# A change to a kernel

A Trainium2 kernel in raw Bass. Each change is traced through the code before it is run; then its result is given, and at the end why.

## The inputs

From the reference program:

~~~python
D_MODEL = 1024
BATCH = 1
SEQ = 256
DEPTH = 4
N_MIXERS = 3
EPS = 1e-6
N_NORMS = 6
D_FF = 2816
CONV_W = 3
ATT_HEADS = 16
ATT_HD = 64
DILATION_PAIRS = ((128, 1), (512, 4), (2048, 16))
N_GROUPS = len(DILATION_PAIRS)
ATT_BLOCK = 128
ROPE_THETA = 500000.0
ROT_DIM = ATT_HD // 4
ML_HEADS = 4
ML_DQK = 128
ML_DV = D_MODEL // ML_HEADS
ML_CHUNK = 64
ML_PROJ = 2 * ML_HEADS * ML_DQK + 2 * ML_HEADS * ML_DV + 2 * ML_HEADS
N_CONV_LAYERS = (DEPTH + 2) // 3
N_ATTN_LAYERS = (DEPTH + 1) // 3
N_MLSTM_LAYERS = DEPTH // 3
kernel_name = "hybrid_conv_dilattn_mlstm_macaron"
_drawn_inputs = setup_inputs
def setup_inputs(seed: int = 0) -> dict:
    key = jax.random.key(seed)
    ks = jax.random.split(key, 18)
    D = D_MODEL
    def w(k, shape, fan_in):
        return jax.random.normal(k, shape, jnp.float32) * fan_in ** -0.5
    return {
        "x": jax.random.normal(ks[0], (BATCH, SEQ, D), jnp.float32),
        "norm_g": 1.0 + 0.05 * jax.random.normal(ks[1], (DEPTH, N_NORMS, D), jnp.float32),
        "ffn1_wg": w(ks[2], (DEPTH, D, D_FF), D),
        "ffn1_wu": w(ks[3], (DEPTH, D, D_FF), D),
        "ffn1_wd": w(ks[4], (DEPTH, D_FF, D), D_FF),
        "ffn2_wg": w(ks[5], (DEPTH, D, D_FF), D),
        "ffn2_wu": w(ks[6], (DEPTH, D, D_FF), D),
        "ffn2_wd": w(ks[7], (DEPTH, D_FF, D), D_FF),
        "conv_w_in": w(ks[8], (N_CONV_LAYERS, D, 3 * D), D),
        "conv_k": w(ks[9], (N_CONV_LAYERS, CONV_W, D), CONV_W),
        "conv_w_out": w(ks[10], (N_CONV_LAYERS, D, D), D),
        "attn_w_in": w(ks[11], (N_ATTN_LAYERS, D, N_GROUPS * 3 * ATT_HEADS * ATT_HD), D),
        "attn_w_out": w(ks[12], (N_ATTN_LAYERS, ATT_HEADS * ATT_HD, D), ATT_HEADS * ATT_HD),
        "mlstm_w_in": w(ks[13], (N_MLSTM_LAYERS, D, ML_PROJ), D),
        "mlstm_b_i": 0.01 * jax.random.normal(ks[14], (N_MLSTM_LAYERS, ML_HEADS), jnp.float32),
        "mlstm_b_f": jnp.linspace(3.0, 6.0, ML_HEADS, dtype=jnp.float32)[None, :]
                     + 0.01 * jax.random.normal(ks[15], (N_MLSTM_LAYERS, ML_HEADS), jnp.float32),
        "mlstm_w_out": w(ks[16], (N_MLSTM_LAYERS, ML_HEADS * ML_DV, D), ML_HEADS * ML_DV),
    }
def setup_inputs(seed=0):
    import zlib
    import numpy as np
    out = dict(_drawn_inputs(seed))
    spreads = {}
    factors = {'mlstm_b_i': 56.402}
    for name, (base, spread) in spreads.items():
        noise = np.random.default_rng([zlib.crc32(name.encode()), seed]).standard_normal(out[name].shape)
        drawn = base * np.exp(spread * noise) if base else spread * noise
        out[name] = __import__('jax').numpy.asarray(drawn.astype(out[name].dtype))
    for name, factor in factors.items():
        out[name] = (out[name] * factor).astype(out[name].dtype)
    return out
~~~

## The kernel

This version passes the check below. Parts that the changes do not touch are left out, as marked.

~~~python
from contextlib import ExitStack
import concourse.bass as bass
from concourse import mybir
F32 = mybir.dt.float32
F32R = mybir.dt.float32r
ALU = mybir.AluOpType
ACT = mybir.ActivationFunctionType
P = 128
D = 1024
SEQ = 256
TILES = SEQ // P
DEPTH = 4
D_FF = 2816
EPS = 1e-6
KD = D // P
CHUNK = 256
CHUNKS = D_FF // CHUNK
# ... lines 18 to 24 stand in the diff
PIECE = 2048
RAW = 3
RING = 6
CONV_W = 3
CONV_STEPS = D // 256
# ... lines 30 to 32 left out
ROT = HD // 4
# ... lines 34 to 39 left out
DQK = 128
# ... lines 41 to 49 left out
X_SHIFT = {"ffn": 0, "conv": 0, "att": 0, "ml": 32}
FFN_PIECES = 3 * CHUNKS
# ... lines 52 to 55 left out
LAYER_KINDS = ("conv", "att", "ml", "conv")
KINDS = [k for mixer in LAYER_KINDS for k in ("ffn", mixer, "ffn")]
# ... lines 58 to 60 left out
SUBLAYERS = len(KINDS)
QK = 2 * NG
ML_ORDER = (8, 9, 10, 0, 1, 2, 3, 4, 5, 6, 7, 11)
Y_SCALE = {"ffn": 0.5, "conv": 1.0, "att": 1.0, "ml": 1.0}
GU_BANK = 0
T_BANK = 2
Y_BANK = 4
S_BANK = ((2, 3), (6, 7))
PT_BLOCKS = (((0, 2), (0, 3), (1, 2), (1, 3)), ((0, 0), (0, 1), (1, 0), (1, 1)), ((0, 4), (1, 4)))
PT_PARTS = len(PT_BLOCKS)
FIRST_BANKS = ((4, 5, 0), (1, 6, 7))
CONV_ORDER = (1, 2, 0, 3)
BLOCK_B12, BLOCK_B11, BLOCK_B22, BLOCK_B21 = range(4)
SEVEN = ((1, 1, "corner", 0), (6, 3, "corner", 2), (7, 7, "corner", 1), (4, 2, "sum", 3), (5, 5, "sum", 0),
         (2, 6, "sum", 2), (3, 4, "sum", 1))
# ... lines 76 to 88 stand in the diff
        def sb(name, shape, dt=F32):
            return ctx.enter_context(nc.sbuf_tensor(name, shape, dt))
        def sem(name):
            return ctx.enter_context(nc.semaphore(name))
        ps = ctx.enter_context(nc.psum_tensor("ps", [P, 8, 512], F32))
        raw = sb("raw", [P, RAW, PIECE])
        w_high = sb("w_high", [P, RING, PIECE], F32R)
        w_low = sb("w_low", [P, RING, PIECE], F32R)
        oT_hi = sb("oT_hi", [P, KD, SEQ], F32R)
        oT_lo = sb("oT_lo", [P, KD, SEQ], F32R)
        x = sb("x", [P, TILES, D])
        xn = sb("xn", [P, TILES, D])
        gain = sb("gain", [P, 2, D])
        mean_y = sb("mean_y", [P, TILES, 2])
        mean_x = sb("mean_x", [P, TILES])
        mean_eps = sb("mean_eps", [P, 2 * TILES])
        rstd_y = sb("rstd_y", [P, TILES])
        rstd_x = sb("rstd_x", [P, TILES])
        minus_half = sb("minus_half", [P, 1])
        xT_both = sb("xT_both", [P, 2 * KD * SEQ + max(X_SHIFT.values())], F32R)
# ... lines 109 to 146 left out
        ml_mask = sb("ml_mask", [P, 2 * P])
        tri = sb("tri", [P, P])
        ones = sb("ones", [P, P])
        gw_raw = sb("gw_raw", [P, KD, 2 * NH])
        gw_both = sb("gw_both", [P, KD, 4 * NH], F32R)
# ... lines 152 to 157 stand in the diff
        assert used[0] <= ROPE_AT
        sums = xn[:, :, :].rearrange("p t c -> p (t c)")
        oT_hi_flat = oT_hi[:, :, :].rearrange("p k c -> p (k c)")
        oT_lo_flat = oT_lo[:, :, :].rearrange("p k c -> p (k c)")
# ... lines 162 to 170 left out
        piece_used = sem("piece_used")
        y_ready = sem("y_ready")
        y_mean = sem("y_mean")
        y_rstd = sem("y_rstd")
        y_gained = sem("y_gained")
        x_updated = sem("x_updated")
        x_mean = sem("x_mean")
        x_rstd = sem("x_rstd")
# ... lines 179 to 184 stand in the diff
        xT_split = sem("xT_split")
        gain_landed = sem("gain_landed")
        consts_set = sem("consts_set")
# ... lines 188 to 192 left out
        hT_split = sem("hT_split")
# ... lines 194 to 199 left out
        joined = sem("joined")
# ... lines 201 to 302 left out
        def ffn_no(sub):
            return KINDS[:sub].count("ffn")
        def conv_no(sub):
            return KINDS[:sub].count("conv")
        OT = {"ffn": 0, "conv": CONV_STEPS, "att": 2 * QUARTERS, "ml": NH}
        def ot_before(sub):
# ... lines 309 to 319 stand in the diff
            return SEVENS * ffn_no(sub)
        def half_of(c, first, last):
            return slice((c % 2) * 1024 + first * P, (c % 2) * 1024 + last * P)
        def free_part(sub, c):
            return w_of(sub) + down_piece(c) + 1
        def after_ffn(joint):
# ... lines 326 to 331 stand in the diff
            return sum(3 if kind == "ffn" else 2 for kind in KINDS[:joint - 1])
        def xT_bank(joint, t, b):
            if t and joint < SUBLAYERS and KINDS[joint] == "ffn":
                return Y_BANK + b
# ... lines 336 to 394 left out
        def _(pe):
# ... lines 396 to 398 left out
            def products(acc, lh, ll, rh, rl, start, stop, goes_on=False):
                nc.tensor.matmul(acc, lh, rh, start=start, stop=False, skip_group_check=goes_on)
                nc.tensor.matmul(acc, lh, rl, start=False, stop=False, skip_group_check=goes_on)
                return nc.tensor.matmul(acc, ll, rh, start=False, stop=stop, skip_group_check=goes_on)
# ... lines 403 to 406 left out
            def arriving(acc, joint, t, half, p, width, first_col):
                tok, slot = slice(t * P, (t + 1) * P), p % RING
                rows = [(k, slice(first_col + (k - 4 * half) * width, first_col + (k - 4 * half + 1) * width))
                        for k in range(4 * half, 4 * half + 4)]
                pe.wait_ge(xT_high_done, 4 * joint + 2 * t + half + 1)
# ... lines 412 to 415 left out
                for k, cols in rows:
                    nc.tensor.matmul(acc, xT_low()[:, k, tok], w_high[:, slot, cols], start=False, stop=False)
                weights_ready(p)
                for k, cols in rows:
                    last = nc.tensor.matmul(acc, xT_high()[:, k, tok], w_low[:, slot, cols], start=False, stop=k == KD - 1)
# ... lines 421 to 448 stand in the diff
                def early_block(i, first_x=False, meanwhile=None):
                    c, t = early(sub, i)
                    bank_free(i)
                    for half in range(2):
                        p = w0 + early_piece(c) + half
# ... lines 454 to 458 left out
                        for k in () if first_x else range(4 * half, 4 * half + 4):
                            tok = slice(t * P, (t + 1) * P)
# ... lines 461 to 510 left out
                def seven(c, first, last, turn=0):
# ... lines 512 to 515 left out
                    for bank, row, kind, col in SEVEN[first:last]:
# ... lines 517 to 520 left out
                        tok, cols = half_of(c, row, row + 1), slice(col * HALF, (col + 1) * HALF)
                        if kind == "corner":
                            rh, rl = corner[:, c % 2, 0, cols], corner[:, c % 2, 1, cols]
                        else:
                            rh, rl = w_high[:, p % RING, cols], w_low[:, p % RING, cols]
                        if bank == SEVEN[last - 1][0]:
# ... lines 527 to 529 left out
                            for part in range(2):
                                some = slice(part * 256, part * 256 + 256)
                                done = nc.tensor.matmul(ps[:, bank, some], ll, rh[:, some], start=False, stop=c == SEVENS - 1 and part == 1)
                            continue
                        done = products(ps[:, bank, :], oT_hi_flat[:, tok], oT_lo_flat[:, tok], rh, rl, c == 0,
# ... lines 535 to 537 left out
                def unit(c, turn=0):
                    block(2 * c + 2, w0 + block_piece(2 * c + 2), turn)
                    seven(c, 0, SEVEN_SPLIT, turn)
                    block(2 * c + 3, w0 + block_piece(2 * c + 3), turn)
                    seven(c, SEVEN_SPLIT, len(SEVEN), turn)
# ... lines 543 to 553 left out
                transpose_h(2)
                block(4, w0 + block_piece(4))
                transpose_h(3)
# ... lines 557 to 590 stand in the diff
                    tok = slice(t * P, (t + 1) * P)
                    for q in range(OUT_PIECES):
                        slot = (p0 + q) % RING
                        weights_ready(p0 + q)
                        if t == 0 and q % 2 == 0:
                            pe.wait_ge(oT_split, ot_before(sub) + OT[KINDS[sub]] * (q // 2 + 1) // 2)
# ... lines 597 to 602 left out
                        if t == 1:
                            last.then_inc(piece_used, 1)
                        elif q >= OUT_PIECES - 2:
                            last.then_inc(y_ready, 1)
# ... lines 607 to 616 left out
            def tokens_first(slot, acc, t, meanwhile=None):
                for k in range(KD):
                    tok, cols = slice(t * P, (t + 1) * P), slice(k * 256, (k + 1) * 256)
# ... lines 620 to 624 left out
            def first_three(sub, t, tile0_done, first=0, last=2):
                for i in range(first, last + 1):
                    p, acc = w_of(sub) + i, ps[:, FIRST_BANKS[t][i], 0:256]
# ... lines 628 to 660 left out
                def unit(quarter, n):
                    i, t = att_unit(quarter, n)
                    p = w0 + att_piece(quarter, i)
                    weights_ready(p)
                    pe.wait_ge(proj_copied, n - 5 if quarter == 0 and n < 8 else UNITS * quarter + n - 1)
                    acc = ps[:, att_bank(quarter, n), 0:256]
                    if 1 <= i <= QK:
                        last = features_half(p % RING, acc, t)
                    else:
                        last = tokens_first(p % RING, acc, t)
                    last.then_inc(proj_ready if t == 0 else piece_used, 1)
# ... lines 672 to 904 left out
        def _(act):
            act.dma_start(ident[:, :], ident_in).then_inc(ident_landed, 16)
            act.dma_start(gain_T, first_gain).then_inc(gain_landed, 16)
            act.wait_ge(consts_set, 1)
            nc.scalar.activation(silu[:, 0, 0:1], minus_half[:, :], ACT.Silu)
            def high(p, turn=0):
                if p >= PIECES:
                    return
                act.wait_ge(raw_landed[p % RAW], 16 * (p // RAW + 1) + 32 * turn)
                if p >= RING:
# ... lines 915 to 929 stand in the diff
                else:
                    act.wait_ge(x_landed[t], 16)
                nc.scalar.activation(xn[:, t, :], x[:, t, :], ACT.Square, scale=1.0 / 32,
                                     accum_out=mean_x[:, t:t + 1]).then_inc(x_mean, 1)
            def first_xT(t, b):
                act.wait_ge(xT_in_psum, 2 * t + b + 1)
                if t == 0 and b == 0:
                    act.wait_ge(gain_landed, 16)
                for k in range(4):
                    last = nc.scalar.activation(xT_tile(0, b, t)[:, k, :], x_in_psum(xT_bank(0, t, b))[:, k, :], ACT.Copy,
                                                scale=gain_T[:, 4 * b + k:4 * b + k + 1])
                last.then_inc(xT_high_done, 1)
            def xT(joint, t, halves=(0, 1)):
                for b in halves:
                    act.wait_ge(xT_in_psum, 4 * joint + 2 * t + b + 1)
                    nc.scalar.activation(xT_tile(0, b, t), x_in_psum(xT_bank(joint, t, b)),
                                         ACT.Copy).then_inc(xT_high_done, 1)
            def silu_of(sub, i, turn=0):
                if i < EARLY and early(sub, i)[1] == 0:
                    act.wait_ge(gu_ready, 2 * ffn_no(sub) + early(sub, i)[0] + 1)
                else:
                    p = early_piece(early(sub, i)[0]) + 1 if i < EARLY else block_piece(i)
                    act.wait_ge(piece_used, w_of(sub) + p + 1 + RING * turn)
                nc.scalar.activation(silu[:, i % 2, :], ps[:, gu_bank(i), 0:SEQ], ACT.Silu).then_inc(silu_done, 1)
# ... lines 954 to 974 left out
            def chunk_high(sub, c):
                act.wait_ge(h_ready, BLOCKS * ffn_no(sub) + 2 * c + 2)
                act.wait_ge(piece_used, free_part(sub, c - 2))
                nc.scalar.activation(oT_hi_flat[:, half_of(c, 0, 4)], h_all[:, c % 2, 0:4, :].rearrange("p a b -> p (a b)"),
                                     ACT.Copy).then_inc(hT_high_done, 1)
            def first_part_out(sub):
                act.wait_ge(piece_used, free_part(sub, SEVENS - 1))
                nc.scalar.activation(sums[:, 0:HALF], ps[:, 1, :], ACT.Copy).then_inc(first_copied, 1)
            def h_high(sub, i):
                act.wait_ge(h_ready, BLOCKS * ffn_no(sub) + i + 1)
                nc.scalar.activation(oT_hi[:, h_slot(i), :], h_of(i), ACT.Copy).then_inc(hT_high_done, 1)
# ... lines 986 to 1005 left out
            def load_gains(joint):
                act.dma_start(gain[:, 0, :], gains[2 * joint + 1].partition_broadcast(P)).then_inc(gain_landed, 16)
                if joint + 1 < SUBLAYERS:
                    act.dma_start(gain[:, 1, :], gains[2 * joint + 2].partition_broadcast(P)).then_inc(gain_landed, 16)
# ... lines 1010 to 1019 stand in the diff
                    square_y(joint, 1, 0)
                    square_y(joint, 1, 1)
# ... lines 1022 to 1028 stand in the diff
                    first_xT(0, 1)
                    act.wait_ge(raw_landed[0], 16)
                    nc.scalar.activation(w_high[:, 0, PIECE // 2:PIECE], raw[:, 0, PIECE // 2:PIECE], ACT.Copy)\
# ... lines 1032 to 1054 left out
            def ffn(sub):
                w0 = w_of(sub)
                def unit(c, turn=0):
                    p = w0 + block_piece(2 * c + 2)
                    silu_of(sub, 2 * c + 2, turn=turn)
                    high(p + 4, turn)
                    corners_high(sub, c + 1, turn)
                    silu_of(sub, 2 * c + 3, turn=turn)
                    sums_high(sub, c + 1, turn)
                    seven_h_high(sub, c + 1, turn)
                    high(p + 6, turn)
# ... lines 1066 to 1086 left out
                high(w0 + 9)
                silu_of(sub, 5)
                seven_h_high(sub, 2)
# ... lines 1090 to 1119 stand in the diff
                    if t == 0:
                        act.wait_ge(conv_tile0, 3 * conv_no(sub) + part + 1)
                    else:
                        act.wait_ge(piece_used, w0 + part + 1)
                    nc.scalar.activation(to[:, t, :], ps[:, FIRST_BANKS[t][part], 0:256], ACT.Copy).then_inc(token_copied, 1)
                def o_high(s):
                    n = CONV_ORDER.index(s)
                    act.wait_ge(conv_ready, n0 + n + 1)
                    nc.scalar.activation(oT_hi[:, 2 * n:2 * n + 2, :], z, ACT.Copy).then_inc(oT_high_done, 1)
# ... lines 1129 to 1148 left out
            def attention(sub):
                w0 = w_of(sub)
                def exp(quarter, pair, t):
                    act.wait_ge(max_ready, 4 * quarter + 2 * pair + 2 - t)
                    for e in range(2):
                        some = probs[:, 2 * pair + e, T_PROBS[t]]
                        last = nc.scalar.activation(some, some, ACT.Exp, scale=HD ** -0.5, bias=nmax[:, pair, t, e:e + 1],
                                                    accum_out=den[:, pair, t, e:e + 1])
# ... lines 1157 to 1289 left out
        def _(dve):
            nc.vector.memset(minus_half[:, :], -0.5).then_inc(consts_set, 1)
            nc.vector.memset(ones[:, :], 1.0).then_inc(consts_set, 1)
            def low(p, turn=0):
                if p >= PIECES:
                    return
                dve.wait_ge(piece_high, p + 1 + RING * turn)
                nc.vector.tensor_tensor(w_low[:, p % RING, :], raw[:, p % RAW, :], w_high[:, p % RING, :],
                                        ALU.subtract).then_inc(piece_split, 1)
            def gain_y(joint, t, half):
                n, cols = TILES * (joint - 1) + t, slice(half * 512, (half + 1) * 512)
                dve.wait_ge(y_mean, 2 * n + half + 1)
                if half == 0:
                    nc.vector.tensor_scalar(mean_first[:, t:t + 1], mean_y[:, t, 0:1], EPS / Y_SCALE[KINDS[joint - 1]] ** 2, None,
                                            ALU.add).then_inc(y_eps, 1)
                else:
                    dve.wait_ge(y_eps, n + 1)
                    nc.vector.tensor_tensor(mean_eps[:, t:t + 1], mean_y[:, t, 1:2], mean_first[:, t:t + 1],
                                            ALU.add).then_inc(y_sum, 1)
                dve.wait_ge(gain_landed, 16 * min(1 + 2 * joint, 2 * SUBLAYERS))
                nc.vector.tensor_tensor(xn[:, t, cols], ps[:, Y_BANK + 2 * t + half, :], gain[:, 0, cols],
                                        ALU.mult).then_inc(y_gained, 1)
            def update_x(joint, t):
                n = TILES * (joint - 1) + t
                dve.wait_ge(y_gained, 2 * n + 2)
                dve.wait_ge(y_rstd, n + 1)
                for half in range(2 if joint == SUBLAYERS and t else 1):
# ... lines 1317 to 1331 stand in the diff
                    last = nc.vector.scalar_tensor_tensor(out=xT_tile(1, b, t)[:, k, :], in0=x_in_psum(xT_bank(0, t, b))[:, k, :],
                                                          scalar=gain_T[:, 4 * b + k:4 * b + k + 1], in1=xT_tile(0, b, t)[:, k, :],
                                                          op0=ALU.mult, op1=ALU.subtract)
                last.then_inc(xT_split, 1)
            def xT(joint, t, halves=(0, 1)):
                for b in halves:
                    dve.wait_ge(xT_high_done, 4 * joint + 2 * t + b + 1)
                    nc.vector.tensor_tensor(xT_tile(1, b, t), x_in_psum(xT_bank(joint, t, b)), xT_tile(0, b, t),
                                            ALU.subtract).then_inc(xT_split, 1)
            def times_up(sub, i, turn=0):
                dve.wait_ge(silu_done, BLOCKS * ffn_no(sub) + i + 1 + 4 * turn)
                if i >= EARLY:
                    dve.wait_ge(hT_split, H_SPLITS * ffn_no(sub) + i // 2 - 1 + 2 * turn)
                nc.vector.tensor_tensor(h_of(i) if i >= EARLY else h[:, i % 2, :], silu[:, i % 2, :],
                                        ps[:, gu_bank(i), SEQ:2 * SEQ], ALU.mult).then_inc(h_ready, 1)
# ... lines 1347 to 1362 left out
            def sum_w(sub, c, turn=0, steps=(0, 1)):
                p, n = w_of(sub) + down_piece(c), 3 * (sevens_before(sub) + c + 2 * turn)
                part = raw[:, p % RAW, :].rearrange("p (b c) -> p b c", b=4)
                to = sums.rearrange("p (b c) -> p b c", b=4)
# ... lines 1367 to 1383 left out
            def sums_low(sub, c, turn=0):
                p = w_of(sub) + down_piece(c)
                dve.wait_ge(piece_high, p + 1 + RING * turn)
                nc.vector.tensor_tensor(w_low[:, p % RING, :], sums, w_high[:, p % RING, :], ALU.subtract).then_inc(sums_split, 1)
            def chunk_low(sub, c):
                dve.wait_ge(hT_high_done, H_SPLITS * ffn_no(sub) + c + 1)
                nc.vector.tensor_tensor(oT_lo_flat[:, half_of(c, 0, 4)], h_all[:, c % 2, 0:4, :].rearrange("p a b -> p (a b)"),
                                        oT_hi_flat[:, half_of(c, 0, 4)], ALU.subtract).then_inc(hT_split, 1)
            def join(sub):
                n = 7 * ffn_no(sub)
# ... lines 1394 to 1408 stand in the diff
                                        ALU.subtract).then_inc(hT_split, 1)
            def rotate(quarter, i):
                no, g = qk_no(quarter, i), (i - 1) // 2
                q, to = qk[no % 3], (qT if i % 2 else kT)[:, g, :, :]
                half, other = ROT // 2, partner[no % 2]
# ... lines 1414 to 1420 left out
                nc.vector.tensor_tensor(to, q, rope[:, 0, :, :], ALU.mult)
                dve.wait_ge(partner_found, no + 1)
                nc.vector.tensor_tensor(other, other, rope[:, 1, :, :], ALU.mult).then_inc(rope_products, 1)
                dve.wait_ge(rope_products, no + 1)
# ... lines 1425 to 1444 stand in the diff
                    update_x(joint, 1)
                if joint == SUBLAYERS:
                    return
                if joint == 0:
                    pre_norm(joint, 1)
                    dve.wait_ge(first_landed, 16)
                    nc.vector.tensor_copy(w_high[:, 0, 0:PIECE // 2], raw[:, 0, 0:PIECE // 2]).then_inc(first_high, 1)
# ... lines 1452 to 1456 left out
                    nc.vector.tensor_tensor(w_low[:, 0, PIECE // 2:PIECE], raw[:, 0, PIECE // 2:PIECE],
                                            w_high[:, 0, PIECE // 2:PIECE], ALU.subtract).then_inc(piece_split, 1)
# ... lines 1459 to 1479 left out
            def ffn(sub):
                w0 = w_of(sub)
                def unit(c, turn=0):
                    p = w0 + block_piece(2 * c + 2)
                    times_up(sub, 2 * c + 2, turn)
                    low(p + 3, turn)
                    low(p + 4, turn)
                    sum_w(sub, c + 1, turn)
                    times_up(sub, 2 * c + 3, turn)
                    sum_h(sub, c + 1, turn)
                    corners_low(sub, c + 1, turn)
                    seven_h_low(sub, c + 1, turn)
                    sums_low(sub, c + 1, turn)
# ... lines 1493 to 1520 left out
                times_up(sub, 5)
                sum_h(sub, 2)
                seven_h_low(sub, 2)
# ... lines 1524 to 1554 stand in the diff
                dve.wait_ge(loaded, CONSTS)
                nc.vector.memset(cu[:, :, 0:2], 0.0).then_inc(pads_zeroed, 1)
                dve.wait_ge(pads_zeroed, layer + 1)
                for t in range(TILES):
# ... lines 1559 to 1561 left out
                    else:
                        dve.wait_ge(piece_used, w0 + 2)
                    nc.vector.tensor_tensor(cu_tok[:, t, :], c_tok[:, t, :], ps[:, FIRST_BANKS[t][1], 0:256],
                                            ALU.mult).then_inc(token_cu_ready, 1)
# ... lines 1566 to 1684 left out
            def mlstm(sub):
# ... lines 1686 to 1692 left out
                for t in range(TILES):
                    some = nc.vector.tensor_tensor(gates[:, t, :], ps[:, 6, t * 4 * NH:t * 4 * NH + 2 * NH],
# ... lines 1695 to 1810 left out
    done = {"ffn": 0, "conv": 0, "att": 0, "ml": 0}
    for sub, kind in enumerate(KINDS):
# ... lines 1813 to 1857 left out
    half = ROT // 2
# ... lines 1859 to 1866 left out
        at = T_PROBS[t].start
# ... lines 1868 to 1896 left out
~~~

## The check

Each version is built for the chip and then run in the instruction-level simulator with its race detector on. The run must end, and the outputs must be finite and agree with the reference within bounds. A version can fail by a data race, a semaphore race, a deadlock, NaN or inf, wrong values, a read of memory that it has not written, or a refusal by the build. The simulator fills memory that was never written with NaN and refuses most reads of bytes that still belong to an earlier tile.

## Change 1, to the kernel above

~~~diff
--- before.py
+++ after.py
@@ -18,7 +18,7 @@
 FT = CHUNK // P
 BLOCKS = D_FF // P
 EARLY = 4
-SEVENS = 8
+SEVENS = 9
 HALF = D // 2
 CORNER_AT = 48
 WARM_UP = 17
@@ -76,13 +76,13 @@
 SEVEN_SPLIT = 3
 FIRST_SUM_BANK = SEVEN[SEVEN_SPLIT][0]
 def gu_bank(i):
-    return GU_BANK + (i % 2 if i < EARLY or i >= BLOCKS - 4 else 0)
+    return GU_BANK + (i % 2 if i < EARLY or i >= BLOCKS - 2 else 0)
 def early_piece(c):
     return 2 * c
 def block_piece(i):
-    return {4: 4, 5: 6}.get(i, i + i // 2 - 1) if i < BLOCKS - 2 else 3 * CHUNKS - 5 + i - (BLOCKS - 2)
+    return {4: 4, 5: 6}.get(i, i + i // 2 - 1)
 def down_piece(c):
-    return {0: 5, CHUNKS - 3: 3 * CHUNKS - 3, CHUNKS - 2: 3 * CHUNKS - 2, CHUNKS - 1: 3 * CHUNKS - 1}.get(c, 3 * c + 4)
+    return {0: 5, CHUNKS - 1: 3 * CHUNKS - 1}.get(c, 3 * c + 4)
 def build(nc, x_in, gains, first_gain, stream, gate_w, gate_b, conv_k, ident_in, rope_in, att_mask_in, ml_mask_in,
           tri_in, out):
     with ExitStack() as ctx:
@@ -152,6 +152,11 @@
         gw_high, gw_low = gw_both[:, :, 0:2 * NH], gw_both[:, :, 2 * NH:4 * NH]
         gate_bias = sb("gate_bias", [P, 2 * NH])
         mean_first = sb("mean_first", [P, TILES])
+        mean_gained = sb("mean_gained", [P, 2])
+        cross = sb("cross", [P, 2])
+        both = sb("both", [P, 2])
+        added = sb("added", [P, 1])
+        norm_scratch = xT_both[:, 0:3 * D]
         silu = from_region([2, SEQ])
         h_all = from_region([2, 8, P])
         h = h_all[:, 1, 4:8, :].rearrange("p (a b) c -> p a (b c)", a=2)
@@ -179,6 +184,10 @@
         y_eps = sem("y_eps")
         y_sum = sem("y_sum")
         x_sum = sem("x_sum")
+        gained_mean = sem("gained_mean")
+        cross_ready = sem("cross_ready")
+        added_ready = sem("added_ready")
+        half_updated = sem("half_updated")
         xn_ready = sem("xn_ready")
         xT_in_psum = sem("xT_in_psum")
         xT_high_done = sem("xT_high_done")
@@ -309,11 +318,11 @@
             return sum(OT[k] for k in KINDS[:sub])
         def early(sub, i):
             return (i // 2, i % 2) if sub == 0 else (i % 2, i // 2)
-        H_SPLITS = SEVENS + 1 + 4
+        H_SPLITS = SEVENS + 1 + 2
         def splits_up_to(i):
-            return i // 2 + 1 if i < BLOCKS - 4 else SEVENS + 1 + i - (BLOCKS - 4) + 1
+            return i // 2 + 1 if i < BLOCKS - 2 else SEVENS + 1 + i - (BLOCKS - 2) + 1
         def h_slot(i):
-            return i % 4 if i < BLOCKS - 2 else 4 + i - (BLOCKS - 2)
+            return 4 + i % 2 if i < BLOCKS - 2 else i % 2
         def h_of(i):
             return h_all[:, i // 2 % 2, 2 * (i % 2):2 * (i % 2) + 2, :].rearrange("p a b -> p (a b)")
         def sevens_before(sub):
@@ -326,6 +335,10 @@
             return joint > 0 and KINDS[joint - 1] == "ffn"
         def after_att(joint):
             return joint > 0 and KINDS[joint - 1] == "att"
+        def short_norm(joint, t):
+            return after_ffn(joint) and joint < SUBLAYERS and t == 0
+        def x_means_up_to(joint, t):
+            return sum(1 if short_norm(j, 0) else 2 for j in range(joint)) + (0 if short_norm(joint, 0) else 1) + t
         def before_ffn(joint):
             return joint < SUBLAYERS and KINDS[joint] == "ffn"
         def y_before(joint):
@@ -421,28 +434,28 @@
                 return last
             def weights_ready(p):
                 pe.wait_ge(piece_split, p + 1)
-            def transpose_x(joint, t):
-                pe.wait_ge(xn_ready, TILES * joint + t + 1)
+            def transpose_x(joint, t, halves=(0, 1)):
                 if joint == 0 and t == 0:
                     pe.wait_ge(ident_landed, 16)
-                for b in range(2):
+                for b in halves:
+                    pe.wait_ge(xn_ready, 3 * joint + (3 if t else b + 1))
                     if t == 1 and joint:
                         pe.wait_ge(xT_split, 4 * joint + b + 1)
                     for k in range(4):
                         f = (4 * b + k) * P
                         last = nc.tensor.transpose(ps[:, xT_bank(joint, t, b), k * P:(k + 1) * P], xn[:, t, f:f + P], ident[:, :])
                     last.then_inc(xT_in_psum, 1)
-            def transpose_next(sub):
+            def transpose_next(sub, halves=(0, 1)):
                 if sub + 1 < SUBLAYERS:
-                    transpose_x(sub + 1, 0)
+                    transpose_x(sub + 1, 0, halves)
             def x_ready(joint, t, half=1):
                 pe.wait_ge(xT_split, 4 * joint + 2 * t + half + 1)
             def ffn(sub):
                 h0, s0, w0 = BLOCKS * ffn_no(sub), H_SPLITS * ffn_no(sub), w_of(sub)
                 def bank_free(i, turn=0):
-                    if i == BLOCKS - 3:
+                    if i == BLOCKS - 1:
                         pe.wait_ge(first_copied, ffn_no(sub) + 1)
-                    elif EARLY < i <= BLOCKS - 4:
+                    elif EARLY < i <= BLOCKS - 2:
                         pe.wait_ge(h_ready, h0 + i + 4 * turn)
                     elif i >= 2:
                         pe.wait_ge(h_ready, h0 + i - 1)
@@ -557,34 +570,43 @@
                 seven(0, 0, len(SEVEN))
                 block(5, w0 + block_piece(5))
                 seven(1, 0, len(SEVEN))
-                with pe.Fori(0, (SEVENS - 4) // 2) as turn:
+                with pe.Fori(0, (SEVENS - 3) // 2) as turn:
                     unit(2, turn)
                     unit(3, turn)
-                for c in range(SEVENS - 2, SEVENS):
-                    unit(c)
-                for i in range(BLOCKS - 4, BLOCKS):
+                unit(SEVENS - 1)
+                for i in range(BLOCKS - 2, BLOCKS):
                     block(i, w0 + block_piece(i))
-                for t in range(TILES):
+                def chunk(c, t, half):
+                    p = w0 + down_piece(c)
+                    for j in range(FT):
+                        cols = slice(j * D + half * 512, j * D + half * 512 + 512)
+                        tok, at = slice(t * P, (t + 1) * P), h_slot(FT * c + j)
+                        ends = c == CHUNKS - 1 and j == FT - 1
+                        if ends and t == 1 and half == 1:
+                            transpose_next(sub, (0,))
+                            acc = ps[:, Y_BANK + 3, :]
+                            for rh in (w_high, w_low):
+                                nc.tensor.matmul(acc, oT_hi[:, at, tok], rh[:, p % RING, cols], start=False, stop=False,
+                                                 skip_group_check=True)
+                            transpose_next(sub, (1,))
+                            return nc.tensor.matmul(acc, oT_lo[:, at, tok], w_high[:, p % RING, cols], start=False, stop=True,
+                                                    skip_group_check=True)
+                        last = products(ps[:, Y_BANK + 2 * t + half, :], oT_hi[:, at, tok], oT_lo[:, at, tok],
+                                        w_high[:, p % RING, cols], w_low[:, p % RING, cols], False, ends, goes_on=True)
+                    return last
+                pe.wait_ge(joined, 7 * ffn_no(sub) + 5)
+                for c in range(CHUNKS - 2, CHUNKS):
+                    pe.wait_ge(hT_split, s0 + splits_up_to(FT * c + 1))
+                    weights_ready(w0 + down_piece(c))
                     for half in range(2):
-                        for c in range(CHUNKS - 3, CHUNKS):
-                            p = w0 + down_piece(c)
-                            if t == 0 and half == 0:
-                                if c == SEVENS:
-                                    pe.wait_ge(joined, 7 * (ffn_no(sub) + 1))
-                                pe.wait_ge(hT_split, s0 + splits_up_to(FT * c + 1))
-                                weights_ready(p)
-                            if t == 1 and half == 1 and c == CHUNKS - 1:
-                                transpose_next(sub)
-                            for j in range(FT):
-                                cols = slice(j * D + half * 512, j * D + half * 512 + 512)
-                                tok, at = slice(t * P, (t + 1) * P), h_slot(FT * c + j)
-                                last = products(ps[:, Y_BANK + 2 * t + half, :], oT_hi[:, at, tok], oT_lo[:, at, tok],
-                                                w_high[:, p % RING, cols], w_low[:, p % RING, cols], False,
-                                                c == CHUNKS - 1 and j == FT - 1, goes_on=True)
-                            if t == 1 and half == 1:
-                                last.then_inc(piece_used, 1)
-                            elif c == CHUNKS - 1:
-                                last.then_inc(y_ready, 1)
+                        last = chunk(c, 0, half)
+                        if c == CHUNKS - 1:
+                            last.then_inc(y_ready, 1)
+                pe.wait_ge(joined, 7 * ffn_no(sub) + 7)
+                chunk(CHUNKS - 2, 1, 0)
+                chunk(CHUNKS - 1, 1, 0).then_inc(y_ready, 1)
+                chunk(CHUNKS - 2, 1, 1).then_inc(piece_used, 1)
+                chunk(CHUNKS - 1, 1, 1).then_inc(piece_used, 1)
             def project_out(sub):
                 p0 = w_of(sub + 1) - OUT_PIECES
                 for t in range(TILES):
@@ -915,15 +937,23 @@
                     act.wait_ge(piece_used, p - RING + 1 + RING * turn)
                 nc.scalar.activation(w_high[:, p % RING, :], raw[:, p % RAW, :], ACT.Copy).then_inc(piece_high, 1)
             def square_y(joint, t, half):
-                if t == 0:
+                if short_norm(joint, t):
+                    act.wait_ge(y_gained, 2 * TILES * (joint - 1) + half + 1)
+                elif t == 0:
                     act.wait_ge(y_ready, y_before(joint) + half + 1)
                 elif half == 0 and after_ffn(joint):
                     act.wait_ge(y_ready, y_before(joint) + 3)
                 else:
                     act.wait_ge(piece_used, BASE[joint] - 1 + half)
-                nc.scalar.activation(xn[:, t, half * 512:(half + 1) * 512], ps[:, Y_BANK + 2 * t + half, :], ACT.Square,
+                to = norm_scratch[:, half * 512:(half + 1) * 512] if short_norm(joint, t) else xn[:, t, half * 512:(half + 1) * 512]
+                nc.scalar.activation(to, ps[:, Y_BANK + 2 * t + half, :], ACT.Square,
                                      scale=1.0 / (32 * Y_SCALE[KINDS[joint - 1]]),
                                      accum_out=mean_y[:, t, half:half + 1]).then_inc(y_mean, 1)
+            def square_gained(joint, half):
+                cols = slice(half * 512, (half + 1) * 512)
+                act.wait_ge(y_gained, 2 * TILES * (joint - 1) + half + 1)
+                nc.scalar.activation(norm_scratch[:, D + half * 512:D + (half + 1) * 512], xn[:, 0, cols], ACT.Square, scale=1.0 / 32,
+                                     accum_out=mean_gained[:, half:half + 1]).then_inc(gained_mean, 1)
             def square_x(joint, t):
                 if joint:
                     act.wait_ge(x_updated, TILES * (joint - 1) + t + 1)
@@ -1010,10 +1040,10 @@
             def joint_part(joint):
                 w0 = w_of(joint)
                 if joint:
-                    square_y(joint, 0, 0)
-                    if after_ffn(joint):
-                        high(w0 + 2)
-                    square_y(joint, 0, 1)
+                    for half in range(2):
+                        square_y(joint, 0, half)
+                        if short_norm(joint, 0):
+                            square_gained(joint, half)
                     if not after_ffn(joint):
                         high(w0 + 2)
                 if joint == SUBLAYERS:
@@ -1022,7 +1052,8 @@
                     act.wait_ge(x_updated, TILES * SUBLAYERS + 1)
                     act.dma_start(out[P:2 * P, 512:D], x[:, 1, 512:D]).then_inc(stored, 16)
                     return
-                square_x(joint, 0)
+                if not short_norm(joint, 0):
+                    square_x(joint, 0)
                 if joint == 0:
                     square_x(joint, 1)
                     first_xT(0, 0)
@@ -1090,30 +1121,23 @@
                 corners_high(sub, 2)
                 sums_high(sub, 2)
                 high(w0 + 11)
-                with act.Fori(0, (SEVENS - 4) // 2) as turn:
+                with act.Fori(0, (SEVENS - 3) // 2) as turn:
                     unit(2, turn)
                     unit(3, turn)
-                unit(SEVENS - 2)
-                silu_of(sub, BLOCKS - 6)
-                high(w0 + 27)
-                silu_of(sub, BLOCKS - 5)
-                chunk_high(sub, SEVENS)
-                high(w0 + 28)
-                first_part_out(sub)
-                high(w0 + 29)
                 silu_of(sub, BLOCKS - 4)
-                h_high(sub, BLOCKS - 4)
                 high(w0 + 30)
                 high(w0 + 31)
                 silu_of(sub, BLOCKS - 3)
-                h_high(sub, BLOCKS - 3)
                 high(w0 + 32)
+                first_part_out(sub)
+                chunk_high(sub, SEVENS)
+                high(w0 + FFN_PIECES)
+                high(w0 + FFN_PIECES + 1)
                 silu_of(sub, BLOCKS - 2)
                 h_high(sub, BLOCKS - 2)
-                high(w0 + FFN_PIECES)
+                high(w0 + FFN_PIECES + 2)
                 silu_of(sub, BLOCKS - 1)
                 h_high(sub, BLOCKS - 1)
-                high(w0 + FFN_PIECES + 1)
             def conv(sub):
                 w0, n0 = w_of(sub), CONV_STEPS * conv_no(sub)
                 def copy_token_rows(t, part, to):
@@ -1317,15 +1341,61 @@
                     cols = slice(512 * half, 512 * (half + 1)) if joint == SUBLAYERS and t else slice(0, D)
                     nc.vector.scalar_tensor_tensor(out=x[:, t, cols], in0=xn[:, t, cols], scalar=rstd_y[:, t:t + 1],
                                                    in1=x[:, t, cols], op0=ALU.mult, op1=ALU.add).then_inc(x_updated, 1)
+            def short_chain(joint):
+                n, k = TILES * (joint - 1), ffn_no(joint - 1)
+                halves = [slice(half * 512, (half + 1) * 512) for half in range(2)]
+                dve.wait_ge(gain_landed, 16 * (1 + 2 * joint))
+                for half, cols in enumerate(halves):
+                    dve.wait_ge(y_ready, y_before(joint) + half + 1)
+                    nc.vector.tensor_tensor(xn[:, 0, cols], ps[:, Y_BANK + half, :], gain[:, 0, cols],
+                                            ALU.mult).then_inc(y_gained, 1)
+                    dve.wait_ge(y_gained, 2 * n + half + 1)
+                    nc.vector.tensor_tensor_reduce(norm_scratch[:, 2 * D + half * 512:2 * D + (half + 1) * 512], xn[:, 0, cols],
+                                                   x[:, 0, cols], 2.0 / D, 0.0, ALU.mult, ALU.add,
+                                                   cross[:, half:half + 1]).then_inc(cross_ready, 1)
+                    dve.wait_ge(y_mean, 2 * n + half + 1)
+                    if half == 0:
+                        nc.vector.tensor_scalar(mean_first[:, 0:1], mean_y[:, 0, 0:1], EPS / Y_SCALE[KINDS[joint - 1]] ** 2,
+                                                None, ALU.add).then_inc(y_eps, 1)
+                    else:
+                        dve.wait_ge(y_eps, n + 1)
+                        nc.vector.tensor_tensor(mean_eps[:, 0:1], mean_y[:, 0, 1:2], mean_first[:, 0:1],
+                                                ALU.add).then_inc(y_sum, 1)
+                dve.wait_ge(cross_ready, 2 * k + 2)
+                nc.vector.tensor_tensor(both[:, 0:1], cross[:, 0:1], cross[:, 1:2], ALU.add).then_inc(added_ready, 1)
+                dve.wait_ge(gained_mean, 2 * k + 2)
+                nc.vector.tensor_tensor(both[:, 1:2], mean_gained[:, 0:1], mean_gained[:, 1:2], ALU.add).then_inc(added_ready, 1)
+                dve.wait_ge(added_ready, 3 * k + 2)
+                dve.wait_ge(y_rstd, n + 1)
+                nc.vector.scalar_tensor_tensor(out=added[:, :], in0=both[:, 1:2], scalar=rstd_y[:, 0:1], in1=both[:, 0:1],
+                                               op0=ALU.mult, op1=ALU.add).then_inc(added_ready, 1)
+                dve.wait_ge(added_ready, 3 * k + 3)
+                nc.vector.scalar_tensor_tensor(out=mean_eps[:, TILES:TILES + 1], in0=added[:, :], scalar=rstd_y[:, 0:1],
+                                               in1=mean_eps[:, TILES:TILES + 1], op0=ALU.mult,
+                                               op1=ALU.add).then_inc(x_sum, 1)
+                for half, cols in enumerate(halves):
+                    done = nc.vector.scalar_tensor_tensor(out=x[:, 0, cols], in0=xn[:, 0, cols], scalar=rstd_y[:, 0:1],
+                                                          in1=x[:, 0, cols], op0=ALU.mult, op1=ALU.add)
+                    if half == 0:
+                        done.then_inc(half_updated, 1)
+                        dve.wait_ge(half_updated, k + 1)
+                        dve.wait_ge(x_rstd, TILES * joint + 1)
+                    else:
+                        done.then_inc(x_updated, 1)
+                        dve.wait_ge(x_updated, n + 1)
+                    nc.vector.scalar_tensor_tensor(out=xn[:, 0, cols], in0=x[:, 0, cols], scalar=rstd_x[:, 0:1],
+                                                   in1=gain[:, 1, cols], op0=ALU.mult, op1=ALU.mult).then_inc(xn_ready, 1)
             def pre_norm(joint, t):
-                dve.wait_ge(x_mean, TILES * joint + t + 1)
+                dve.wait_ge(x_mean, x_means_up_to(joint, t))
                 nc.vector.tensor_scalar(mean_eps[:, TILES + t:TILES + t + 1], mean_x[:, t:t + 1], EPS, None, ALU.add).then_inc(x_sum, 1)
                 dve.wait_ge(x_rstd, TILES * joint + t + 1)
-                if joint == 0:
-                    nc.vector.tensor_scalar(xn[:, t, :], x[:, t, :], rstd_x[:, t:t + 1], None, ALU.mult).then_inc(xn_ready, 1)
-                    return
-                nc.vector.scalar_tensor_tensor(out=xn[:, t, :], in0=x[:, t, :], scalar=rstd_x[:, t:t + 1],
-                                               in1=gain[:, 1, :], op0=ALU.mult, op1=ALU.mult).then_inc(xn_ready, 1)
+                for cols in (slice(0, D),) if t else (slice(0, D // 2), slice(D // 2, D)):
+                    if joint == 0:
+                        nc.vector.tensor_scalar(xn[:, t, cols], x[:, t, cols], rstd_x[:, t:t + 1], None,
+                                                ALU.mult).then_inc(xn_ready, 1)
+                    else:
+                        nc.vector.scalar_tensor_tensor(out=xn[:, t, cols], in0=x[:, t, cols], scalar=rstd_x[:, t:t + 1],
+                                                       in1=gain[:, 1, cols], op0=ALU.mult, op1=ALU.mult).then_inc(xn_ready, 1)
             def first_xT(t, b):
                 dve.wait_ge(xT_high_done, 2 * t + b + 1)
                 for k in range(4):
@@ -1394,15 +1464,17 @@
                 u = [sums[:, i * HALF:(i + 1) * HALF] for i in range(4)]
                 dve.wait_ge(first_copied, ffn_no(sub) + 1)
                 nc.vector.tensor_tensor(u[1], ps[:, 2, :], u[0], ALU.add).then_inc(joined, 1)
-                nc.vector.tensor_tensor(ps[:, 6, :], ps[:, 6, :], u[0], ALU.add).then_inc(joined, 1)
                 dve.wait_ge(joined, n + 1)
                 nc.vector.tensor_tensor(u[3], ps[:, 5, :], u[1], ALU.add).then_inc(joined, 1)
                 nc.vector.tensor_tensor(u[2], ps[:, 3, :], u[1], ALU.add).then_inc(joined, 1)
                 dve.wait_ge(joined, n + 3)
-                nc.vector.tensor_tensor(ps[:, 7, :], ps[:, 7, :], u[3], ALU.add).then_inc(joined, 1)
-                dve.wait_ge(joined, n + 4)
                 nc.vector.tensor_tensor(ps[:, 4, :], u[2], ps[:, 4, :], ALU.subtract).then_inc(joined, 1)
                 nc.vector.tensor_tensor(ps[:, 5, :], ps[:, 5, :], u[2], ALU.add).then_inc(joined, 1)
+            def join_second(sub, half):
+                n = 7 * ffn_no(sub)
+                dve.wait_ge(joined, n + (1 if half == 0 else 2))
+                u = sums[:, 3 * half * HALF:(3 * half + 1) * HALF]
+                nc.vector.tensor_tensor(ps[:, 6 + half, :], ps[:, 6 + half, :], u, ALU.add).then_inc(joined, 1)
             def h_low(sub, i):
                 dve.wait_ge(hT_high_done, H_SPLITS * ffn_no(sub) + splits_up_to(i))
                 nc.vector.tensor_tensor(oT_lo[:, h_slot(i), :], h_of(i), oT_hi[:, h_slot(i), :],
@@ -1425,20 +1497,25 @@
                 nc.vector.tensor_tensor(to, to, other, ALU.add).then_inc(rope_done, 1)
             def joint_part(joint):
                 w0 = w_of(joint)
-                if joint:
+                if short_norm(joint, 0):
+                    short_chain(joint)
+                elif joint:
                     gain_y(joint, 0, 0)
                     gain_y(joint, 0, 1)
                     update_x(joint, 0)
                     if not after_ffn(joint) and not after_att(joint):
                         low(w0 + 2)
-                if joint < SUBLAYERS:
+                if joint < SUBLAYERS and not short_norm(joint, 0):
                     pre_norm(joint, 0)
-                if joint and after_ffn(joint):
-                    low(w0 + 2)
                 if joint:
-                    gain_y(joint, 1, 0)
-                    if joint < SUBLAYERS:
-                        xT(joint, 0)
+                    if short_norm(joint, 0):
+                        xT(joint, 0, (0,))
+                        gain_y(joint, 1, 0)
+                        xT(joint, 0, (1,))
+                    else:
+                        gain_y(joint, 1, 0)
+                        if joint < SUBLAYERS:
+                            xT(joint, 0)
                     if after_att(joint):
                         low(w0 + 2)
                     gain_y(joint, 1, 1)
@@ -1524,31 +1601,26 @@
                 sum_w(sub, 2)
                 corners_low(sub, 2)
                 sums_low(sub, 2)
-                with dve.Fori(0, (SEVENS - 4) // 2) as turn:
+                with dve.Fori(0, (SEVENS - 3) // 2) as turn:
                     unit(2, turn)
                     unit(3, turn)
-                unit(SEVENS - 2)
-                times_up(sub, BLOCKS - 6)
-                low(w0 + 26)
-                low(w0 + 27)
-                times_up(sub, BLOCKS - 5)
-                chunk_low(sub, SEVENS)
-                low(w0 + 28)
-                join(sub)
                 times_up(sub, BLOCKS - 4)
                 low(w0 + 29)
-                h_low(sub, BLOCKS - 4)
                 low(w0 + 30)
+                low(w0 + 31)
                 times_up(sub, BLOCKS - 3)
-                low(w0 + 31)
-                h_low(sub, BLOCKS - 3)
+                low(w0 + 32)
+                join(sub)
+                low(w0 + FFN_PIECES)
                 times_up(sub, BLOCKS - 2)
-                low(w0 + 32)
+                chunk_low(sub, SEVENS)
                 h_low(sub, BLOCKS - 2)
+                low(w0 + FFN_PIECES + 1)
                 times_up(sub, BLOCKS - 1)
+                join_second(sub, 0)
                 h_low(sub, BLOCKS - 1)
-                low(w0 + FFN_PIECES)
-                low(w0 + FFN_PIECES + 1)
+                join_second(sub, 1)
+                low(w0 + FFN_PIECES + 2)
             def conv(sub):
                 w0, layer = w_of(sub), conv_no(sub)
                 n0, o0 = CONV_STEPS * layer, ot_before(sub)
~~~

### Trace

1. Hunks in order.
- `SEVENS` 8 to 9; `gu_bank`, `block_piece`, `down_piece` re-indexed.
- New SBUF `mean_gained`, `cross`, `both`, `added`; `norm_scratch` is a view of `xT_both` (F32R); four new semaphores.
- `H_SPLITS` is 12; `splits_up_to`, `h_slot` changed; `short_norm`, `x_means_up_to` added.
- PE: `transpose_x` waits `xn_ready` per half; `bank_free`; a three-turn loop; new tail with `chunk`, `joined` 5 and 7.
- ACT: `square_y` short path, `square_gained`, `joint_part`, FFN tail.
- DVE: `short_chain`, `pre_norm` in halves, `join` split off `join_second`, `joint_part`, FFN tail.

2. Piece order. BLOCKS = 22, CHUNKS = 11, FFN_PIECES = 33. `block_piece`: 18→26, 19→27, 20→29, 21→30. `down_piece`: 7→25, 8→28, 9→31, 10→32. PE consumes 26, 27, 28 (the sevens of unit 8), 29, 30, 31, 32, in ascending order. Loop units are c = 2..7, a step of 6 pieces per turn, equal to RING. ACT unit c handles p+4 and p+6 with p = 3c+2; c = 7 gives 27, `sums_high(8)` 28, and 29. The tail continues at 30. DVE unit 7 does `low` 26 and 27, and the tail starts at 29. No piece is missed or repeated.

3. Can the tail deadlock? `high(30)` needs `piece_used` 25, `high(31)` 26, `high(32)` 27, which is block 18. `first_part_out` needs `free_part(8)` = 29. `high(33)` needs 28. `high(34)` needs 29. `high(35)` needs 30, block 20, whose `bank_free` waits `h_ready` h0+20 from `times_up(19)`. That follows `low(31)`, whose `high(31)` comes before `silu_of(19)`. Block 21 waits `first_copied` and piece 30, both supplied earlier. `join` needs `first_copied`, after `high(32)`. Every printed wait is reachable.

4. The `h` splits. `times_up(i)` waits `hT_split` i//2−1. For i = 20 that is 9, so chunk 8 is split and `h_all[:,0]` is free. For i = 21 it is also 9, and it writes `h_all[:,0,2:4]`. `chunk_low(9)` gives 10, `h_low(20)` 11, `h_low(21)` 12, matching `splits_up_to` 19→10, 20→11, 21→12. `chunk_high(9)` writes `half_of(9,0,4)` = 1024..1536, which is `oT_hi` slots 4 and 5, matching `h_slot(18)`, `h_slot(19)`. Slots 0 and 1 were read by seven(8); `first_part_out`'s wait for 29 stands earlier on ACT and covers them.

5. PSUM banks. Block 20 uses bank 0 and block 21 bank 1, freed by `first_copied`. `joined` now counts u1, u3, u2, bank 4, bank 5 as 1 to 5. PE's tile-0 chunks into banks 4 and 5 wait for 5. `join_second` adds u0 to bank 6 and u3 (`sums[1536:2048]`, count 2) to bank 7, and PE waits for 7. The arithmetic equals the old `join`. The transposes go to `xT_bank`, while bank 7 accumulates; the default branch of `xT_bank` is left out.

6. `xn_ready` and the split transposes. Each joint now gives 2 increments for tile 0 and 1 for tile 1, matching `3 * joint + (3 if t else b + 1)`. `short_chain` depends on `y_ready` 1 and 2, which are issued before `transpose_next`. `xT(joint,0,(0,))` needs ACT's `xT`. `square_y(joint,1,0)` needs `y_ready` 3, also issued earlier. No cycle forms. `x_means_up_to`: joint 0 gives 1 and 2; joint 1 is short, t=1 gives 2+0+1 = 3; joint 2, t=0 gives 3+1 = 4. These agree with the dropped `square_x`.

7. Bank 4 in the short path. ACT's square waits `y_gained`, the only DVE read of that bank half, so the two reads do not overlap. DVE's second half reads bank 5 while ACT reads bank 4.

8. `norm_scratch` ordering. It spans `xT_both[0:3072]`. PE's last reads of xT are block 21, which precedes the matmul that raises `y_ready`; the Trainium skill, page PSUM, states that matmuls complete in program order. Later, ACT's `xT` waits `xT_in_psum`, which follows `xn_ready`, which follows `cross_ready` 2k+2 and `gained_mean` 2k+2. All scratch writes are finished by then. The write dtype F32R from ACT and from DVE `tensor_tensor` already appears for `w_high` and `w_low`. For `tensor_tensor_reduce` with an F32R output the Trainium skill does not say.

9. Is the old mean still in `mean_eps[:, 2:3]`? The formula is |x + r·g|²/D = old + r·(2x·g/D + r·g²/D), which `added` and `cross` build. A short joint (1, 3, 4, ...) follows joint j−1. Joints 0, 2 and 5 are not short, and `pre_norm` leaves mean+EPS there. Joint 4 follows short joint 3, which left the updated mean+EPS there. In both cases it describes the current x. The read is ordered through `x_rstd` and the intervening chain. The values are right.

10. Writers of `xn[:,0]`. In `short_chain` half 0 is overwritten after `half_updated` and half 1 after `x_updated` n+1, and ACT's `square_gained` reads are covered by `gained_mean`. At the first write, `xn` is also `sums`. Tile 0 spans `sums[0:1024]`, that is u0 and u1. `join_second(0)` reads u0 on DVE. Does anything order the gained write after it? That write waits `y_ready` y_before+1, from tile-0 chunk 10, which waited `joined` 5 and `hT_split` s0+12. `h_low(21)` raises 12 and is issued after `join_second(0)` on the same in-order queue, with its own wait in between. This is a same-engine write after a read, with `h_low`, `join_second(1)` and `low` between. No wait for `joined` 6 stands before the write, so the order rests on the `hT_split` s0+12 wait. The old code was covered by `joined` 7 before any `y_ready`.

11. The update of `x[:,0]`. It follows `cross_ready`, so the reduce reads are done. `x_updated` n+1 is waited by `short_chain` itself, and tile 1's `update_x` comes later on DVE. `y_gained` tile-1 increments also come after ACT's waits, through `xn_ready`. Joint 12 is not short and keeps the old path.

12. Moved `high(w0+35)` and `low(w0+35)`. Slot 35 % 6 last held piece 29, released at count 30. In the last FFN both return at `p >= PIECES`. The raw loader lines are left out. GpSimd's `rstd` code is left out; `y_sum` and `x_sum` keep their counts of one per tile.

13. Weighing. Counts, banks and values close on the printed lines. The riskiest access is the gained write into `xn[:,0,0:512]` after `join_second(0)` reads u0. It is closed only by the `hT_split` s0+12 wait on an increment from a later DVE instruction. The Trainium skill, page PSUM, gives the VectorE queue as strict FIFO. A second risk is a refusal of the F32R reduce output. Neither fault is certain, so the forecast is a pass.

Verdict before the run: it passes the check (chance of passing: 57 in 100).

### Result

The version passed the check. It also gave the right result on a Trainium2 chip.

## Why change 1 passed

A near version failed with a data race:

~~~text
PsumBankConflict: PSUM bank conflict (core 0): Activation READ(ps) and the earlier DVE READ(ps) both use PSUM bank 4, partitions 0-31, and nothing orders them: the earlier instruction is DVE instruction #166 and engine Activation is only synchronized with DVE instructions through #163.
Prior Instruction I-14712 : DVE TensorTensor wait:S[y_ready]>=1 out=[dt.float32@xn_set:[[2048, 128], [1, 512]]] in=[dt.float32@ps_set+2048:[[4096, 128], [1, 512]], dt.float32@gain_set:[[2048, 128], [1, 512]]] op=AluOpType.mult  update:S[y_gained]++1
[cut]
~~~

From that version to this one (the hunks that bear on the fault; 7 others are left out):

~~~diff
--- before.py
+++ after.py
@@ -930,5 +938,7 @@
                 nc.scalar.activation(w_high[:, p % RING, :], raw[:, p % RAW, :], ACT.Copy).then_inc(piece_high, 1)
             def square_y(joint, t, half):
-                if t == 0:
+                if short_norm(joint, t):
+                    act.wait_ge(y_gained, 2 * TILES * (joint - 1) + half + 1)
+                elif t == 0:
                     act.wait_ge(y_ready, y_before(joint) + half + 1)
                 elif half == 0 and after_ffn(joint):
@@ -1335,26 +1346,29 @@
                 halves = [slice(half * 512, (half + 1) * 512) for half in range(2)]
                 dve.wait_ge(gain_landed, 16 * (1 + 2 * joint))
-                dve.wait_ge(y_ready, y_before(joint) + 1)
-                nc.vector.tensor_tensor(xn[:, 0, halves[0]], ps[:, Y_BANK, :], gain[:, 0, halves[0]],
-                                        ALU.mult).then_inc(y_gained, 1)
-                dve.wait_ge(y_mean, 2 * n + 1)
-                nc.vector.tensor_scalar(mean_first[:, 0:1], mean_y[:, 0, 0:1], EPS / Y_SCALE[KINDS[joint - 1]] ** 2, None,
-                                        ALU.add).then_inc(y_eps, 1)
-                dve.wait_ge(y_ready, y_before(joint) + 2)
-                nc.vector.tensor_tensor(xn[:, 0, halves[1]], ps[:, Y_BANK + 1, :], gain[:, 0, halves[1]],
-                                        ALU.mult).then_inc(y_gained, 1)
-                dve.wait_ge(y_mean, 2 * n + 2)
-                dve.wait_ge(y_eps, n + 1)
-                nc.vector.tensor_tensor(mean_eps[:, 0:1], mean_y[:, 0, 1:2], mean_first[:, 0:1],
-                                        ALU.add).then_inc(y_sum, 1)
-                dve.wait_ge(y_gained, 2 * n + 2)
-                nc.vector.tensor_tensor_reduce(norm_scratch[:, D:2 * D], xn[:, 0, :], x[:, 0, :], 2.0 / D, 0.0, ALU.mult,
-                                               ALU.add, cross[:, :]).then_inc(cross_ready, 1)
-                dve.wait_ge(gained_mean, k + 1)
-                dve.wait_ge(cross_ready, k + 1)
+                for half, cols in enumerate(halves):
+                    dve.wait_ge(y_ready, y_before(joint) + half + 1)
+                    nc.vector.tensor_tensor(xn[:, 0, cols], ps[:, Y_BANK + half, :], gain[:, 0, cols],
+                                            ALU.mult).then_inc(y_gained, 1)
+                    dve.wait_ge(y_gained, 2 * n + half + 1)
+                    nc.vector.tensor_tensor_reduce(norm_scratch[:, 2 * D + half * 512:2 * D + (half + 1) * 512], xn[:, 0, cols],
+                                                   x[:, 0, cols], 2.0 / D, 0.0, ALU.mult, ALU.add,
+                                                   cross[:, half:half + 1]).then_inc(cross_ready, 1)
+                    dve.wait_ge(y_mean, 2 * n + half + 1)
+                    if half == 0:
+                        nc.vector.tensor_scalar(mean_first[:, 0:1], mean_y[:, 0, 0:1], EPS / Y_SCALE[KINDS[joint - 1]] ** 2,
+                                                None, ALU.add).then_inc(y_eps, 1)
+                    else:
+                        dve.wait_ge(y_eps, n + 1)
+                        nc.vector.tensor_tensor(mean_eps[:, 0:1], mean_y[:, 0, 1:2], mean_first[:, 0:1],
+                                                ALU.add).then_inc(y_sum, 1)
+                dve.wait_ge(cross_ready, 2 * k + 2)
+                nc.vector.tensor_tensor(both[:, 0:1], cross[:, 0:1], cross[:, 1:2], ALU.add).then_inc(added_ready, 1)
+                dve.wait_ge(gained_mean, 2 * k + 2)
+                nc.vector.tensor_tensor(both[:, 1:2], mean_gained[:, 0:1], mean_gained[:, 1:2], ALU.add).then_inc(added_ready, 1)
+                dve.wait_ge(added_ready, 3 * k + 2)
                 dve.wait_ge(y_rstd, n + 1)
-                nc.vector.scalar_tensor_tensor(out=added[:, :], in0=mean_gained[:, :], scalar=rstd_y[:, 0:1], in1=cross[:, :],
+                nc.vector.scalar_tensor_tensor(out=added[:, :], in0=both[:, 1:2], scalar=rstd_y[:, 0:1], in1=both[:, 0:1],
                                                op0=ALU.mult, op1=ALU.add).then_inc(added_ready, 1)
-                dve.wait_ge(added_ready, k + 1)
+                dve.wait_ge(added_ready, 3 * k + 3)
                 nc.vector.scalar_tensor_tensor(out=mean_eps[:, TILES:TILES + 1], in0=added[:, :], scalar=rstd_y[:, 0:1],
                                                in1=mean_eps[:, TILES:TILES + 1], op0=ALU.mult,
~~~

The fragile place is PSUM banks 4 and 5 at a short joint. Two engines read the same bank there: ScalarE in `square_y` and VectorE in `short_chain`. The Trainium skill, page PSUM, says two engines on one bank and quadrant at once collide, reads against reads included, and that colliding readers mostly get wrong data. The message applies the same rule.

In the starting kernel `gain_y` waited `dve.wait_ge(y_mean, 2 * n + half + 1)` before its read, so ScalarE went first. `short_chain` reads straight after `y_ready`, which drops that order. In the near version `square_y` for `t == 0` also waited only on `y_ready`, so both readers were released by one increment. The message names I-14712, the DVE TensorTensor that waits `y_ready>=1`, reads bank 4 and raises `y_gained`; the Activation reader is cut off and is likely `square_y(1, 0, 0)`.

This version adds `if short_norm(joint, t): act.wait_ge(y_gained, 2 * TILES * (joint - 1) + half + 1)`. At joint 1 that is 1 for bank 4 and 2 for bank 5, the counts raised by the two VectorE reads themselves. VectorE reaches its `y_mean` wait only after raising `y_gained`, so no cycle forms. The version also gave the right result on a chip.

The trace in hindsight. The forecast was right. Step 7 decided it with the `y_gained` wait, though step 13 ranked another access as riskiest. The last sentence of step 7 is false, "DVE's second half reads bank 5 while ACT reads bank 4": in the first pass of its loop `short_chain` waits `y_mean` 2n+1, which ScalarE's square of bank 4 raises, so VectorE reads bank 5 only after that read has ended. The slip is harmless, since the real order is the stricter one. Steps 5 and 12 rested on left-out lines (`xT_bank`, loader, `rstd`). The pass settles the F32R reduce output and shows the detector accepts step 10's write after `join_second`.

To carry over. To be checked when a change moves a PSUM read ahead of the wait that used to order it after another engine's read of the same bank: that something still orders one reader after the other, such as a wait on the other's increment; a shared wait on the matmul's semaphore alone leaves two readers unordered.
